# A change to a kernel

A Trainium2 kernel in raw Bass. Each change is traced through the code before it is run; then its result is given, and at the end why.

## The inputs

From the reference program:

~~~python
D_MODEL = 1024
BATCH = 1
SEQ = 512
DEPTH = 2
CHUNK = 64
MEM_LEN = 256
N_MIXERS = 2
N_A = (DEPTH + 1) // 2
N_B = DEPTH // 2
D_LRU = D_MODEL // 2
LRU_BLOCKS = 8
LRU_BLK = D_LRU // LRU_BLOCKS
CONV_WIDTH = 4
LRU_C = 8.0
FOX_HEADS = 8
FOX_HD = 64
FOX_WIDTH = FOX_HEADS * FOX_HD
Q_BLOCK = 128
XA_HEADS = 4
XA_HD = 128
XA_WIDTH = XA_HEADS * XA_HD
D_FF = 4 * D_MODEL
EPS = 1e-6
NEG_INF = -1e30
D_RWKV = D_MODEL // 2
HEAD_SIZE = 64
N_HEADS = D_RWKV // HEAD_SIZE
D_DECAY_LORA = max(32, int(round(1.8 * D_MODEL ** 0.5 / 32)) * 32)
D_AAA_LORA = max(32, int(round(1.8 * D_MODEL ** 0.5 / 32)) * 32)
D_MV_LORA = max(32, int(round(0.7 * D_MODEL ** 0.5 / 32)) * 32)
D_GATE_LORA = max(32, int(round(0.6 * D_MODEL ** 0.8 / 32)) * 32)
D_POOL = D_MODEL // 2
POOL_WINDOWS = (2, 4, 8, 16)
N_POOL_GROUPS = len(POOL_WINDOWS)
POOL_GROUP = D_POOL // N_POOL_GROUPS
D_FF_2 = ((8 * D_MODEL // 3 + 255) // 256) * 256
N_IN = N_SHIFT + D_POOL + 2 * D_MODEL
def setup_inputs(seed=0):
    out = dict(first_inputs(seed))
    for name, value in second_inputs(seed + 1).items():
        if name != "x":
            out[name + "_2"] = value
    return out
def setup_inputs(seed=0):
    import zlib
    import numpy as np
    out = dict(_drawn_inputs(seed))
    spreads = {}
    factors = {'norm_mem': 8.0,
     'xa_q_gain': 8.0,
     'xa_k_gain': 8.0,
     'b_rgate': 8.0,
     'b_igate': 8.0,
     'fox_q_gain': 8.0,
     'fox_k_gain': 8.0,
     'norm1_g_2': 3.423,
     'v_down_2': 5.148,
     'mu_v_2': 8.0,
     'w_up_2': 8.0,
     'a0_2': 8.0,
     'a_up_2': 3.713,
     'v0_2': 41.435,
     'v_up_2': 5.525,
     'k_k_2': 35.336,
     'k_a_2': 5.481,
     'r_k_2': 2.855,
     'lnx_g_2': 7.761,
     'lnx_b_2': 64.0,
     'pool_scale_2': 5.754,
     'norm2_g_2': 7.276}
    for name, (base, spread) in spreads.items():
        noise = np.random.default_rng([zlib.crc32(name.encode()), seed]).standard_normal(out[name].shape)
        drawn = base * np.exp(spread * noise) if base else spread * noise
        out[name] = __import__('jax').numpy.asarray(drawn.astype(out[name].dtype))
    for name, factor in factors.items():
        out[name] = (out[name] * factor).astype(out[name].dtype)
    return out
~~~

## The kernel

This version passes the check below. Parts that the changes do not touch are left out, as marked.

~~~python
from contextlib import ExitStack
import concourse.bass as bass
from concourse import mybir
F32 = mybir.dt.float32
F32R = mybir.dt.float32r
ALU = mybir.AluOpType
ACT = mybir.ActivationFunctionType
AX = mybir.AxisListType
P = 128
D = 1024
T = 512
KT = D // P
# ... lines 13 to 18 left out
HD = 64
XA_H = 4
CH = 64
# ... lines 22 to 33 left out
WIDE = SLAB + FOX_H
# ... lines 35 to 51 left out
    tiles = [
        [("norm_mix", 16), ("norm_mem", 16), ("norm_mlp", 16), ("conv_w", 16), ("conv_b", 4), ("b_rgate", 4),
         ("b_igate", 4), ("lru_lambda", 4), ("xa_q_gain", 2), ("xa_k_gain", 2), ("fox_q_gain", 1),
         ("fox_k_gain", 1), ("c_2", 8), ("final_g_2", 8), ("norm1_g_2", 16)],
        [("norm2_g_2", 16), ("w0_2", 8), ("a0_2", 8), ("v0_2", 4), ("k_k_2", 8), ("k_a_2", 8), ("r_k_2", 8),
         ("lnx_g_2", 8), ("lnx_b_2", 8), ("pool_scale_2", 8), ("mu_shift_2", 30),
# ... lines 58 to 60 left out
    at = {}
    for i, tile in enumerate(tiles):
        row = 0
# ... lines 64 to 68 left out
class Plan:
# ... lines 70 to 74 left out
        self.bank, self.turn = [], []
        self.ring, self.at, self.uses, self.kept = list(range(BANKS)), 0, [0] * BANKS, None
# ... lines 77 to 79 left out
        self.kept, self.ring, self.at = ring[0], ring[1:], 0
    def give_bank(self):
        self.ring, self.at, self.kept = self.ring[self.at:] + self.ring[:self.at] + [self.kept], 0, None
    def add(self, *key, kept=False):
        assert key not in self.job, key
        if kept:
            b = self.kept
        else:
            b = self.ring[self.at]
            self.at = (self.at + 1) % len(self.ring)
        self.bank.append(b)
        self.turn.append(self.uses[b])
        self.uses[b] += 1
        self.job[key] = self.n
        self.n += 1
    def pair(self, *key):
        for i in range(2):
            self.add(*key, i)
# ... lines 98 to 109 left out
        self.add(name, l, s, b, kept=kept)
# ... lines 111 to 115 left out
        self.add(name, l, s, b, x, kept=kept)
# ... lines 117 to 138 left out
    def walk(self):
# ... lines 140 to 195 left out
        for l in range(2):
# ... lines 197 to 219 left out
            self.pair("L", l, 0)
            self.pair("LT", l, 0)
            self.block("v2", l, 0, 1)
            for m in range(NT + 1):
                p = m - 1
                if m == NT:
                    self.give_bank()
                    self.pair("WU", l, p)
                    self.add("WT", l, p)
                    self.pair("Ark", l, p)
                    for c in state_chunks(p):
                        self.add("NH", l, p, c)
                    self.pair("Arb", l, p)
                    self.half_block("z", l, p // 2, p % 2, 0)
                    self.pair("S", l, p, 0)
                    self.half_block("z", l, p // 2, p % 2, 1)
                    self.pair("U", l, p)
                    self.pair("Y", l, p)
                    break
                for n in range(len(LEVELS)):
                    self.pair("LM", l, m, n)
                    self.pair("TR", l, m, n)
                    if m == 0 and n == 0:
# ... lines 243 to 248 stand in the diff
                        self.pair("WU", l, p)
                    if m and n == 1:
                        self.pair("NH", l, p)
                    if m and n == 2:
                        self.pair("Ark", l, p)
                        self.pair("Arb", l, p)
                    if m and n == 3:
                        self.pair("S", l, p, 1)
                        self.half_block("z", l, p // 2, p % 2, 0, kept=True)
                    if m == 0 and n == 4:
                        for t in range(4):
                            self.add("bon", l, t)
                    if n == 4:
                        for x in range(3):
                            self.add("tok", l, m, x)
                    self.pair("MLM", l, m, n)
                    if m and n == 0:
                        self.add("WT", l, p)
                    if m and n == 1:
                        self.pair("S", l, p, 0)
                    if m and n == 2:
                        self.pair("U", l, p)
                    if m and n == 3:
                        self.pair("Y", l, p)
                    if n == 4:
                        self.add("tok", l, m, 3)
                        self.pair("Akk", l, m)
                if m + 1 < NT:
                    self.pair("L", l, m + 1)
                    self.pair("LT", l, m + 1)
                self.pair("AkkV", l, m)
                self.pair("TF", l, m)
# ... lines 281 to 320 left out
    def step(self, ins):
        self.mark(ins)
        self.settle()
    def settle(self):
        self.eng.wait_ge(self.sem, self.n)
def program(nc, d, out):
    plan = Plan()
    J = plan.job
    VEC = vector_rows()
    ctx = ExitStack()
    with ctx:
# ... lines 332 to 335 left out
        psum = ctx.enter_context(nc.psum_tensor("psum", [P, BANKS, 512], F32))
# ... lines 337 to 343 left out
        ident = sb("ident", [P, P])
# ... lines 345 to 348 left out
        sum_64 = sb("sum_64", [P, P])
# ... lines 350 to 358 left out
        incl = sb("incl", [P, P])
# ... lines 360 to 391 left out
        mo = sb("mo", [P, 2 * KT * T])
# ... lines 393 to 400 left out
        def carve(buf, off, *shape):
            n = 1
            for x in shape:
                n *= x
            assert off + n <= buf.shape[1], (off, shape)
            v = buf[:, off:off + n]
            names = "abcd"[:len(shape)]
            if len(shape) == 1:
                return v
            return v.rearrange(f"p ({' '.join(names)}) -> p {' '.join(names)}",
                               **{k: s for k, s in zip(names, shape)})
        B = 4 * T
# ... lines 413 to 458 left out
        m_sq1, m_rs1 = carve(mo, B, 4, MEM), carve(mo, B + 4 * MEM, 4, MEM)
        R2, K2, A2, KK, BON = (carve(rest, (1 + i) * B, 4, T) for i in range(5))
# ... lines 461 to 463 left out
        HR = carve(rest, o + 2 * T + 4 * HD, T)
# ... lines 465 to 471 left out
        SG, C2, X1, X2 = (carve(mo, i * B, 4, T) for i in range(4))
        Q = 8 * P
        LT, MT, MM0, T1 = (carve(mo, i * T, 2, 4, CH) for i in range(4))
# ... lines 475 to 481 stand in the diff
        KhT = carve(mo, 7 * Q + T, T)
        HS = carve(mo, 7 * Q + T, 2, 4, HD)
        def ring_scratch(l):
            r = raw[:, 1 - plan.slab["g0", (l, 0), 0] % 2, :, :].rearrange("p k n -> p (k n)")
            wu = carve(r, 0, 8, P)
            return wu, wu[:, :, 0:HD], carve(r, Q, 4, P), [VU, carve(r, Q + T, T)]
        mixed = [K2[:, t, :] for t in range(4)] + [A2[:, t, :] for t in range(4)]
        Z = [K2[:, :, t * P:(t + 1) * P] for t in range(4)]
        pool_sum = carve(mo, 7 * Q, 2, T)
        o_val = carve(ho, 0, KT, T)
        o_tok = carve(mo, 0, NT, D)
        made = {}
        def S(name):
            if name not in made:
                made[name] = ctx.enter_context(nc.semaphore(name))
            return made[name]
# ... lines 498 to 518 left out
        def bank(job):
            return psum[:, plan.bank[job], :]
        def ready(eng, job, more=0):
            eng.wait_ge(written, job + 1 + more)
        def evacuated(eng, job, more=0):
            eng.wait_ge(bank_read[plan.bank[job]], plan.turn[job] + 1 + more)
# ... lines 525 to 542 left out
        def bc(m, n=4):
            return m.rearrange("p (a b) -> p a b", a=1).to_broadcast([P, n, m.shape[1]])
# ... lines 545 to 566 left out
        def _(sp):
# ... lines 568 to 570 left out
            for dst, src in vector_loads[0][1::2]:
                sp.dma_start(dst, src).then_inc(s_vec[0], 16)
            def cols(w):
                return w.rearrange("(k p) n -> p k n", p=P)
            def slab(g, src, K=KT, n=SLAB, more=0):
                if g >= 2:
                    sp.wait_ge(raw_used, g - 1 + more)
                dst = raw_wide[:, :, :] if n == WIDE else raw[:, g % 2, 0:K, 0:n]
                sp.dma_start(dst, src).then_inc(landed[g % 2], 16)
# ... lines 580 to 582 left out
            for l in range(2):
                if l == 0:
# ... lines 585 to 589 left out
                    for dst, src in vector_loads[1]:
                        sp.dma_start(dst, src).then_inc(s_vec[1], 16)
# ... lines 592 to 659 left out
        def _(pool):
# ... lines 661 to 704 left out
            q.step(pool.tensor_tensor(ident2[:, :], ident[:, 0:HD], ident[:, HD:P], ALU.add))
            q.step(pool.affine_select(out=strict, in_=blockm[:, 6, :], compare_op=ALU.is_gt, fill=0.0, base=0,
                                      pattern=[[1, P]], channel_multiplier=-1))
# ... lines 708 to 713 stand in the diff
                q.step(pool.affine_select(out=lvl2[:, i, :], in_=lvl2[:, i, :], compare_op=ALU.is_gt, fill=0.0, base=0,
                                          pattern=[[-1, P]], channel_multiplier=1))
            pool.tensor_tensor(lvl[:, :, :], lvl2[:, :, 0:CH], lvl2[:, :, CH:P], ALU.add).then_inc(s_const, 1)
# ... lines 717 to 753 left out
            for l in range(2):
# ... lines 755 to 757 left out
                for t in range(4) if l else ():
                    s = slice(t * P, (t + 1) * P)
                    pool.dma_start(VU[value_rows(t), s], d["v_up_2"][0, :, s]).then_inc(s_lora, 16)
                pool.wait_ge(S("bonus_in"), 4 * l + 4)
                pool.tensor_tensor(K2, K2, C2, ALU.mult).then_inc(S("rows_decayed"), 1)
                pool.tensor_tensor(R2, R2, X1, ALU.mult).then_inc(S("rows_decayed"), 1)
                pool.wait_ge(S("keys_decayed"), 2 * l + 2)
                pool.wait_ge(S("rows_decayed"), 2 * l + 2)
                pool.memset(MB, 0.0).then_inc(S("mb_zero"), 1)
                pool.wait_ge(S("values"), l + 1)
                pool.dma_start(GU[:, 0, :], d["g_up_2"][l, 0:P, :]).then_inc(s_lora, 16)
                for t in range(4):
                    s = slice(t * P, (t + 1) * P)
                    pool.dma_start(GU[gate_rows(l, t), 1, s], d["g_up_2"][l, P:P + 32, s]).then_inc(s_lora, 16)
# ... lines 772 to 774 left out
        def _(act):
# ... lines 776 to 790 left out
            def free(ins, job):
                ins.then_inc(bank_read[plan.bank[job]], 1)
# ... lines 793 to 831 left out
            def raw_hi(ni, gain, tiles):
                for t in tiles:
                    x_ready(act, ni, t)
                    act.activation(hh[:, t, :], xT[:, t, :], ACT.Copy, scale=gain(t)).then_inc(S("norm_hi"), 1)
# ... lines 836 to 843 left out
            def attention(name, l, units, base, parts, cols, o, between=None, fill=None):
                for i in range(units + STORE):
# ... lines 846 to 863 left out
                    if u >= 0:
                        j = J[name + "_o", l, u]
                        ready(act, j)
                        dst, src = o(u, bank(j))
                        act.activation(dst, src, ACT.Copy).then_inc(S("att_hi"), 1)
# ... lines 869 to 873 left out
            for dst, src in vector_loads[0][0::2]:
                act.dma_start(dst, src).then_inc(s_vec[0], 16)
            evacuated(act, J["vec", 0])
            for t in range(4):
                j = J["xT", t]
                ready(act, j)
                act.activation(hh[:, t, :], bank(j), ACT.Copy, scale=V("norm_mix", t)).then_inc(S("norm_hi"), 1)
# ... lines 881 to 891 left out
            act.activation(tk[:, 0, :], tk[:, 0, :], ACT.Sqrt, scale=1.0 / D, bias=epst[:, 0:1]).then_inc(S("x_root"), 1)
            act.activation(tiny[:, 1, 0:2], tiny[:, 0, 0:2], ACT.Sqrt, scale=1.0 / D, bias=epst[:, 0:1])\
               .then_inc(S("mem_root"), 1)
            for l in range(2):
                def mem_high(m):
                    for t in range(KT):
                        act.activation(memh[m][:, t, :], memT[:, t, :], ACT.Copy,
                                       scale=V("norm_mem", 8 * m + t)).then_inc(S("mem_hi"), 1)
# ... lines 900 to 903 left out
                if l == 0:
# ... lines 905 to 912 left out
                    act.activation(tiny[:, 3, 0:4], tiny[:, 2, 0:4], ACT.Exp, scale=-1.0).then_inc(S("lam_exp"), 1)
# ... lines 914 to 954 left out
                    act.activation(U[:, :, 0:T], RB, ACT.Tanh, scale=-1.0).then_inc(S("lru_tanh"), 1)
# ... lines 956 to 982 left out
                else:
# ... lines 984 to 996 left out
                    def turned(name, dst, gain):
                        for t in range(4):
                            j = J[name, t]
                            ready(act, j)
                            act.activation(dst[:, t, :], bank(j), ACT.Copy, scale=gain).then_inc(S("turned_hi"), 1)
# ... lines 1002 to 1017 left out
                    act.activation(fz[:, 1, :], fz[:, 1, :], ACT.Exp, scale=-1.0).then_inc(S("forget_exp"), 1)
# ... lines 1019 to 1123 left out
            for l in range(2):
# ... lines 1125 to 1172 left out
                act.activation(X1, C2, ACT.Exp, scale=-KAPPA).then_inc(S("decays"), 1)
                act.activation(SG, SG, ACT.Exp, scale=-KAPPA).then_inc(S("decays"), 1)
                act.wait_ge(S("decays"), 3 * l + 2)
                act.activation(C2, C2, ACT.Exp, scale=KAPPA).then_inc(S("decays"), 1)
# ... lines 1177 to 1181 left out
                WU, NU, WT, VT = ring_scratch(l)
                def token_major(m, x, dst):
                    j = J["tok", l, m, x]
                    ready(act, j)
                    free(act.activation(dst, bank(j), ACT.Copy), j)
                def four(j):
                    return bank(j)[:, 0:4 * CH].rearrange("p (t n) -> p t n", t=4)
                def turned_left(m):
                    for i in range(2):
                        j = J["LT", l, m, i]
                        ready(act, j)
                        free(act.activation(LT[:, i, :, :], four(j), ACT.Copy), j)
                def level(m, n):
                    for c in range(2):
                        j = J["TR", l, m, n, c]
                        ready(act, j)
                        free(act.activation(MT[:, c, :, :], four(j), ACT.Copy), j)
                def keys_and_values(m):
                    for c in range(2):
# ... lines 1201 to 1223 stand in the diff
                    free(act.activation(WT, bank(j).rearrange("p (j n) -> p j n", j=4), ACT.Copy), j)
                def state_inputs(m):
                    for c in state_chunks(m):
                        j = J["NH", l, m, c]
                        act.wait_ge(S("gs_made"), (2 * NT - 1) * l + 2 * m + c + 1)
                        p = bank(j).rearrange("p (x j n) -> p x j n", x=2, j=4)
# ... lines 1230 to 1235 left out
                def y_out(m):
                    for i in range(2):
# ... lines 1238 to 1240 left out
                        free(act.activation(R2[a:a + HD, :, m * P:(m + 1) * P],
# ... lines 1242 to 1245 left out
                for m in range(NT):
# ... lines 1247 to 1259 left out
                    if m == NT - 1:
                        hi(plan.slab["g0", (l, 0), 0])
# ... lines 1262 to 1267 stand in the diff
                        z_out(m - 1, 0)
                        y_out(m - 1)
# ... lines 1270 to 1272 left out
                    token_major(m, 0, KA[:, 0, :])
# ... lines 1274 to 1277 left out
                    token_major(m, 3, VT[m % 2])
# ... lines 1279 to 1292 left out
                for t in range(4):
                    act.activation(GQ[:, t, :], R2[:, t, :], ACT.Square).then_inc(S("gn_sq"), 1)
# ... lines 1295 to 1303 left out
                for t in range(4):
                    act.wait_ge(S("ya_gated"), 4 * l + t + 1)
                    act.activation(mh[:, t, :], R2[:, t, :], ACT.Copy).then_inc(S("ya_hi"), 1)
# ... lines 1307 to 1361 left out
                def final_values(tiles):
                    for t in tiles:
                        act.activation(o_val[:, t, :], xT[:, t, :], ACT.Copy, scale=V("final_g_2", t)).then_inc(S("final_val"), 1)
# ... lines 1365 to 1403 left out
        def _(dve):
            q = Seq(dve, S("dve_seq"))
            def free(ins, job):
                ins.then_inc(bank_read[plan.bank[job]], 1)
# ... lines 1408 to 1587 left out
            for l in range(2):
# ... lines 1589 to 1695 left out
                else:
# ... lines 1697 to 1710 left out
                    def turned(name, first, high, low, gain):
                        for t in range(4):
                            j = J[name, t]
                            dve.wait_ge(S("turned_hi"), first + t + 1)
                            free(dve.scalar_tensor_tensor(low[:, t, :], bank(j), gain, f32(high[:, t, :]),
                                                          ALU.mult, ALU.subtract), j)
# ... lines 1717 to 1855 left out
            for l in range(2):
# ... lines 1857 to 1883 left out
                for t in range(4):
                    dve.tensor_scalar(KK[:, t, :], K2[:, t, :], V("k_k_2", 4 * l + t), None, ALU.mult).then_inc(S("kk_raw"), 1)
# ... lines 1886 to 1895 left out
                dve.reciprocal(HR, HR).then_inc(S("kk_inv"), 1)
# ... lines 1897 to 1904 left out
                dve.tensor_tensor(A2, X2, KK, ALU.mult).then_inc(S("b_made"), 1)
                dve.wait_ge(S("b_made"), l + 1)
                dve.wait_ge(S("decays"), 3 * l + 3)
                dve.tensor_tensor(A2, A2, C2, ALU.mult).then_inc(S("keys_decayed"), 1)
# ... lines 1909 to 1917 left out
                WU, NU, WT, VT = ring_scratch(l)
                def keys_scaled():
# ... lines 1920 to 1922 left out
                    q.mark(dve.scalar_tensor_tensor(K2, X2, 1.0, K2, ALU.add, ALU.mult))
                    q.settle()
                def bonus_in(t):
                    dve.scalar_tensor_tensor(X2[:, t, :], R2[:, t, :], V("r_k_2", 4 * l + t), K2[:, t, :], ALU.mult, ALU.mult)\
                       .then_inc(S("bonus_in"), 1)
# ... lines 1928 to 1931 left out
                def bonus():
                    for t in range(4):
                        j = J["bon", l, t]
                        ready(dve, j)
                        free(dve.tensor_tensor(BON[:, t, :], bank(j), V2[:, t, :], ALU.mult), j)
                def p4(j):
                    return bank(j).rearrange("p (j n) -> p j n", j=4)
                def pc4(j):
                    return bank(j)[:, 0:4 * CH].rearrange("p (j n) -> p j n", j=4)
# ... lines 1941 to 1947 stand in the diff
                        ready(dve, j)
# ... lines 1949 to 1955 stand in the diff
                    for i in range(2):
                        j = J["S", l, m, c, i]
                        a = slice(HD * i, HD * i + HD)
# ... lines 1959 to 1965 left out
                def inverse_start(m):
                    for i in range(2):
                        j = J["L", l, m, i]
                        ready(dve, j)
                        free(dve.tensor_tensor(T1[:, i, :, :], pc4(j), bc(lvl[:, 0, :]), ALU.mult), j)
# ... lines 1971 to 2072 left out
                dve.reciprocal(HR, HR).then_inc(S("gn_inv"), 1)
                for t in range(7):
# ... lines 2075 to 2079 left out
                    if 1 <= t < 5:
                        evacuated(dve, J["gr", l, t - 1])
                        dve.tensor_tensor(R2[:, t - 1, :], R2[:, t - 1, :], BON[:, t - 1, :], ALU.add).then_inc(S("ya_gated"), 1)
# ... lines 2083 to 2204 left out
        def _(pe):
            todo = [0]
            def start(*key, c=0, jobs=0):
                j = J[key]
                assert j == todo[0], (key, j, todo)
                todo[0] += 1
                if plan.turn[j]:
                    pe.wait_ge(bank_read[plan.bank[j]], plan.turn[j] + (jobs // BANKS) * c)
                return bank(j)
            def done(ins):
                ins.then_inc(written, 1)
# ... lines 2216 to 2223 left out
            def idle_products(n, *key):
                p = ahead(*key)
                for _ in range(n):
                    pe.matmul(p[:, 0:P], ident[:, :], ident[:, :], start=True, stop=True)
# ... lines 2228 to 2376 left out
            for l in range(2):
# ... lines 2378 to 2432 left out
                else:
# ... lines 2434 to 2448 left out
                    def turned(name, src, slab):
                        for s in range(2):
                            for b in range(NT):
                                evacuated(pe, J[slab, l, s, b])
                        for t in range(4):
                            p = start(name, t)
                            for b in range(NT):
                                ins = pe.transpose(p[:, b * P:(b + 1) * P], src[:, b, t * P:(t + 1) * P], ident[:, :])
                            done(ins)
# ... lines 2458 to 2483 left out
                    half = [slice(0, HD), slice(HD, P)]
# ... lines 2485 to 2505 left out
                    def fox_values(j):
                        h, t = j // NT, j % NT
                        p = start("fox_o", l, j)
                        for i in range(2):
                            evacuated(pe, J["fox_t", l, j, i])
                        for k in range(t + 1):
                            for i in range(2):
                                c = (2 * h + i) * HD
                                ins = pe.matmul(p[half[i], 0:P], vtok[:, k, c:c + HD], f_a[:, (2 * j + i) % 4, k * P:(k + 1) * P],
                                                start=(k == 0), stop=(k == t))
                        done(ins)
                    def fox():
                        for t in range(4):
                            evacuated(pe, J["qT", t])
                        evacuated(pe, J["cum", 0])
# ... lines 2521 to 2526 stand in the diff
                            if j >= 3:
# ... lines 2528 to 2535 left out
                def xa_turn(i, p):
                    for k in range(MT_):
                        for s in range(2):
                            ins = pe.transpose(p[:, k * MEM + s * P:k * MEM + (s + 1) * P],
                                               a_p[:, i % RING, s * MEM + k * P:s * MEM + (k + 1) * P], ident[:, :])
# ... lines 2541 to 2573 left out
            for l in range(2):
# ... lines 2575 to 2605 left out
                half = [slice(0, HD), slice(HD, P)]
                def head_sums(p, src):
                    for t in range(4):
                        ins = pe.matmul(p[32 * t:32 * t + 32, :], hsum[:, :], src[:, t, :], start=True, stop=True)
                    return ins
                def head_factors(p, t):
                    a = slice(32 * t, 32 * t + 32)
                    return pe.matmul(p, hexp[a, :], HR[a, :], start=True, stop=True)
                WU, NU, WT, VT = ring_scratch(l)
# ... lines 2615 to 2617 left out
                done(head_sums(start("kn", l), X1))
                linear("r2", l, 1, h, only=0)
                pe.wait_ge(S("kk_inv"), l + 1)
                for t in range(4):
                    done(head_factors(start("kr", l, t), t))
                linear("r2", l, 1, h, only=1)
                linear("v2", l, 0, h, only=0)
# ... lines 2625 to 2639 stand in the diff
                    src = (KK, A2, K2, V2)[x]
                    if (m, x) == (0, 3):
                        pe.wait_ge(S("values"), l + 1)
                    p = start("tok", l, m, x)
                    for t in range(4):
                        part, left = p[:, t * P:(t + 1) * P], src[:, t, m * P:(m + 1) * P]
                        if x == 3:
                            ins = pe.matmul(part, left, cent[:, :], start=True, stop=True)
                        else:
                            ins = pe.transpose(part, left, ident[:, :])
                    done(ins)
                def keys_times_values(m):
# ... lines 2652 to 2655 left out
                    for t in range(4):
                        for i in range(2):
                            for c in range(2):
                                s = chunk[c]
                                ins = pe.matmul(p[c][s, head(i, t)], AK[s, i, t, :], VT[m % 2][s, head(i, t)], start=True, stop=True)
                                if (t, i) == (3, 1):
                                    done(ins)
                def squares_of(name, m, left, right):
                    p = [start(name, l, m, i) for i in range(2)]
                    for t in range(4):
                        for c in range(2):
                            for i in range(2):
                                a, s = half[i], slice(m * P + CH * c, m * P + CH * c + CH)
                                ins = pe.matmul(p[i][chunk[c], t * CH:(t + 1) * CH], left[a, t, s], right[a, t, s],
# ... lines 2670 to 2677 stand in the diff
                                ins = pe.matmul(p[c][half[i], t * CH:(t + 1) * CH], MM[m % 2][chunk[c], i, t, :], ident2[chunk[c], :],
                                                start=True, stop=True)
                                if (t, i) == (3, 1):
                                    done(ins)
                def level_left(m, n):
# ... lines 2683 to 2689 left out
                    for t in range(4):
                        for i in range(2):
                            for c in range(2):
                                ins = pe.matmul(p[c][half[i], t * CH:(t + 1) * CH], LT[chunk[c], i, t, :], MM[m % 2][chunk[c], i, t, :],
# ... lines 2694 to 2700 stand in the diff
                        evacuated(pe, J["TR", l, m, n, c])
                    p = [start("MLM", l, m, n, i) for i in range(2)]
                    for t in range(4):
                        for c in range(2):
                            for i in range(2):
                                ins = pe.matmul(p[i][chunk[c], t * CH:(t + 1) * CH], MT[half[i], c, t, :], T1[half[i], c, t, :],
                                                start=True, stop=True)
                                if (t, c) == (3, 1):
                                    done(ins)
# ... lines 2710 to 2736 stand in the diff
                        evacuated(pe, J["WU", l, m, i])
                    evacuated(pe, J["tok", l, m, 1])
# ... lines 2739 to 2741 left out
                    for t in range(4):
                        g = slice(t * HD, (t + 1) * HD)
                        w = slice(4 * HD + t * HD, 4 * HD + (t + 1) * HD)
                        for i in range(2):
                            for c in cs:
                                s = chunk[c]
                                pe.matmul(p[c][half[i], g], WU[s, 4 * i + t, 0:HD], BT[s, head(i, t)], start=True, stop=True)
                        for i in range(2):
                            for c in cs:
                                s = chunk[c]
                                pe.matmul(p[c][half[i], w], KhT[s, head(i, t)], VT[m % 2][s, head(i, t)], start=True, stop=False)
                        for i in range(2):
                            for c in cs:
                                s = chunk[c]
                                ins = pe.matmul(p[c][half[i], w], BT[s, head(i, t)], WU[s, 4 * i + t, HD:P],
# ... lines 2757 to 2759 left out
                def state_step(m, c):
# ... lines 2761 to 2765 left out
                    for t in range(4):
                        for i in range(2):
                            a = half[i]
                            ins = pe.matmul(p[i][a, t * HD:(t + 1) * HD], GS[a, c, t, :], ST[a, cc % 3, t, :], start=True, stop=True)
                            if t == 3:
                                done(ins)
                def values_new(m):
                    evacuated(pe, J["WT", l, m])
                    pe.wait_ge(S("state"), (4 * NT - 2) * l + 4 * m + 2)
                    p = [start("U", l, m, i) for i in range(2)]
                    for t in range(4):
                        for c in range(2):
                            for i in range(2):
                                a, s = half[i], chunk[c]
                                ins = pe.matmul(p[i][s, t * HD:(t + 1) * HD], WT[a, t, s], ST[a, (2 * m + c) % 3, t, :],
# ... lines 2781 to 2783 left out
                def outputs(m):
                    for i in range(2):
# ... lines 2786 to 2794 stand in the diff
                                a, x = half[i], t * P + CH * c
                                pe.matmul(p[i][a, x:x + CH], ST[a, (2 * m + c) % 3, t, :],
                                          R2[a, t, m * P + CH * c:m * P + CH * c + CH], start=False, stop=False)
                    for i in range(2):
# ... lines 2799 to 2809 stand in the diff
                    linear_part(("z", l, t // 2, t % 2, x), t % 2, h, slice(x * 2 * P, (x + 1) * 2 * P), range(a, b))
                squares_of("L", 0, KK, A2)
                squares_of("LT", 0, A2, KK)
                linear("v2", l, 0, h, only=1)
                for m in range(NT):
# ... lines 2815 to 2822 left out
                    if m:
                        solve_turned(m - 1)
# ... lines 2825 to 2834 left out
                        z_part(m - 1, 0, 0, 3)
                    level_left(m, 2)
# ... lines 2837 to 2844 stand in the diff
                    if m:
                        values_new(m - 1)
                        z_part(m - 1, 0, 3, 6)
# ... lines 2848 to 2853 stand in the diff
                    level_right(m, 3)
                    if m:
# ... lines 2856 to 2865 stand in the diff
                    level_right(m, 4)
                    tokens(m, 3)
                    squares_of("Akk", m, K2, KK)
                    if m + 1 < NT:
                        squares_of("L", m + 1, KK, A2)
                        squares_of("LT", m + 1, A2, KK)
# ... lines 2872 to 2874 left out
                        z_part(m - 1, 1, 0, 4 if m < NT - 1 else KT)
# ... lines 2876 to 2884 stand in the diff
                values_new(m)
# ... lines 2886 to 2896 left out
                done(head_sums(start("gvar", l), GQ))
# ... lines 2898 to 2989 left out
~~~

## The check

Each version is built for the chip and then run in the instruction-level simulator with its race detector on. The run must end, and the outputs must be finite and agree with the reference within bounds. A version can fail by a data race, a semaphore race, a deadlock, NaN or inf, wrong values, a read of memory that it has not written, or a refusal by the build. The simulator fills memory that was never written with NaN and refuses most reads of bytes that still belong to an earlier tile.

## Change 1, to the kernel above

~~~diff
--- before.py
+++ after.py
@@ -243,6 +243,7 @@
                         self.block("v2", l, 1, 0)
                     if m == 0 and n == 3:
                         self.block("v2", l, 1, 1, kept=True)
+                        self.add("bs", l)
                     if m >= 2 and n == 0:
                         self.half_block("z", l, (m - 2) // 2, (m - 2) % 2, 1, kept=True)
                     if m and n == 0:
@@ -475,7 +476,7 @@
         MB = carve(mo, 2 * Q, 8, P)
         MM = [MM0, carve(mo, 6 * T, 2, 4, CH)]
         AK = GS = carve(mo, 7 * T, 2, 4, CH)
-        AR, AB = carve(mo, 4 * Q, 8, P), carve(mo, 5 * Q, 8, P)
+        AR, AB = carve(mo, 4 * Q, 8, CH), carve(mo, 5 * Q, 8, CH)
         GQ = carve(mo, 4 * Q, 4, T)
         KA = carve(mo, 6 * Q, 2, T)
         BT = carve(mo, 7 * Q, T)
@@ -708,6 +709,7 @@
             q.step(pool.affine_select(out=incl[:, :], in_=blockm[:, 6, :], compare_op=ALU.is_ge, fill=0.0, base=0,
                                       pattern=[[1, P]], channel_multiplier=-1))
             q.step(pool.tensor_tensor(strict2[:, :], strict[:, 0:CH], strict[:, CH:P], ALU.add))
+            q.step(pool.tensor_tensor(incl[:, 0:CH], incl[:, 0:CH], incl[:, CH:P], ALU.add))
             for i in range(6):
                 q.step(pool.tensor_tensor(lvl2[:, i, :], blockm[:, i + 1, :], blockm[:, i, :], ALU.subtract))
             for i in range(6):
@@ -1201,23 +1203,23 @@
                         s = slice(CH * c, CH * c + CH)
                         j = J["AkkV", l, m, c]
                         ready(act, j)
-                        free(act.activation(KA[s, 1, :], bank(j)[s, :], ACT.Copy), j)
+                        free(act.activation(KA[s, 1, :], bank(j)[s, :], ACT.Copy, scale=-1.0), j)
                 def inverse(m):
-                    for i in range(2):
-                        j = J["TF", l, m, i]
+                    for c in range(2):
+                        j = J["TF", l, m, c]
                         ready(act, j)
-                        p = bank(j).rearrange("p (h n) -> p h n", h=4)
-                        for c in range(2):
-                            s = slice(CH * c, CH * c + CH)
-                            ins = act.activation(MB[s, 4 * i:4 * i + 4, s], p[0:CH, :, s], ACT.Copy)
+                        s = slice(CH * c, CH * c + CH)
+                        for i in range(2):
+                            ins = act.activation(MB[s, 4 * i:4 * i + 4, s], four(j)[HD * i:HD * i + HD], ACT.Copy)
                         free(ins, j)
                 def keys_values_solved(m):
-                    for i in range(2):
-                        j = J["WU", l, m, i]
+                    for c in range(2):
+                        j = J["WU", l, m, c]
                         ready(act, j)
                         p = bank(j).rearrange("p (j n) -> p j n", j=4)
-                        act.activation(WU[:, 4 * i:4 * i + 4, 0:HD], p[:, :, 0:HD], ACT.Copy)
-                        free(act.activation(WU[:, 4 * i:4 * i + 4, HD:P], p[:, :, HD:P], ACT.Copy, scale=-1.0), j)
+                        for i in range(2):
+                            ins = act.activation(WU[CH * c:CH * c + CH, 4 * i:4 * i + 4, :], p[HD * i:HD * i + HD], ACT.Copy)
+                        free(ins, j)
                 def keys_turned(m):
                     j = J["WT", l, m]
                     ready(act, j)
@@ -1262,6 +1264,9 @@
                     level(m, 2)
                     level(m, 3)
                     if m == 0:
+                        j = J["bs", l]
+                        ready(act, j)
+                        free(act.activation(HR, bank(j), ACT.Copy), j)
                         own_part("v2", 1, 1, c0 + 11, v_dst[:, 3, :])
                         hi(plan.slab["z", l, 1])
                     if m:
@@ -1941,7 +1946,7 @@
                 def masked(name, m, i, dst, mask):
                     j = J[name, l, m, i]
                     ready(dve, j)
-                    free(dve.tensor_tensor(dst[:, 4 * i:4 * i + 4, :], p4(j), bc(mask[:, :]), ALU.mult), j)
+                    free(dve.tensor_tensor(dst[:, 4 * i:4 * i + 4, :], pc4(j), bc(mask[:, :]), ALU.mult), j)
                 def keys_masked(m):
                     for i in range(2):
                         j = J["Akk", l, m, i]
@@ -1949,7 +1954,7 @@
                         free(dve.tensor_tensor(AK[:, i, :, :], pc4(j), bc(strict2[:, :]), ALU.mult), j)
                 def rows_masked(m, name, dst):
                     for i in range(2):
-                        masked(name, m, i, dst, incl)
+                        masked(name, m, i, dst, incl[:, 0:CH])
                 def state_step(m, c):
                     cc = 2 * m + c
                     evacuated(dve, J["NH", l, m, c])
@@ -2521,6 +2526,8 @@
                         for j in range(PAIRS + 3):
                             if j < PAIRS:
                                 fox_scores(j)
+                            if j in (8, 12):
+                                idle_products(7, "fox_t", l, j - 2, 0)
                             if 2 <= j < PAIRS + 2:
                                 fox_turn(j - 2, 0)
                                 fox_turn(j - 2, 1)
@@ -2625,15 +2632,6 @@
                 pe.wait_ge(S("keys_decayed"), 2 * l + 2)
                 half = [slice(0, HD), slice(HD, P)]
                 chunk = [slice(0, CH), slice(CH, P)]
-                def products(name, m, left, right):
-                    ms = slice(m * P, (m + 1) * P)
-                    p = [start(name, l, m, i) for i in range(2)]
-                    for t in range(4):
-                        for i in range(2):
-                            a = half[i]
-                            ins = pe.matmul(p[i][:, t * P:(t + 1) * P], left[a, t, ms], right[a, t, ms], start=True, stop=True)
-                            if t == 3:
-                                done(ins)
                 def head(i, t):
                     return slice((2 * t + i) * HD, (2 * t + i + 1) * HD)
                 def tokens(m, x):
@@ -2670,8 +2668,8 @@
                                                 start=True, stop=True)
                                 if (t, c) == (3, 1):
                                     done(ins)
-                def turned(m, n):
-                    p = [start("TR", l, m, n, c) for c in range(2)]
+                def turned(m, *name):
+                    p = [start(*name, c) for c in range(2)]
                     for t in range(4):
                         for i in range(2):
                             for c in range(2):
@@ -2694,7 +2692,7 @@
                                                 start=True, stop=True)
                                 if (t, i) == (3, 1):
                                     done(ins)
-                    turned(m, n)
+                    turned(m, "TR", l, m, n)
                 def level_right(m, n):
                     for c in range(2):
                         evacuated(pe, J["LM", l, m, n, c])
@@ -2710,27 +2708,28 @@
                 def inverse_turned(m):
                     for i in range(2):
                         evacuated(pe, J["MLM", l, m, len(LEVELS) - 1, i])
-                    for i in range(2):
-                        p = start("TF", l, m, i)
-                        for t in range(4):
-                            ins = pe.transpose(p[0:CH, t * P:(t + 1) * P], MM[m % 2][:, i, t, :], ident[:, :])
-                        done(ins)
+                    turned(m, "TF", l, m)
                 def solve(m):
                     for i in range(2):
                         evacuated(pe, J["TF", l, m, i])
                         evacuated(pe, J["AkkV", l, m, i])
                     evacuated(pe, J["tok", l, m, 0])
-                    for i in range(2):
-                        p = start("WU", l, m, i)
-                        for t in range(4):
-                            ins = pe.matmul(p[:, t * P:(t + 1) * P], MB[:, 4 * i + t, :], KA[:, :, head(i, t)], start=True, stop=True)
-                        done(ins)
+                    p = [start("WU", l, m, c) for c in range(2)]
+                    for t in range(4):
+                        for i in range(2):
+                            for c in range(2):
+                                s = chunk[c]
+                                ins = pe.matmul(p[c][half[i], t * P:(t + 1) * P], MB[s, 4 * i + t, s], KA[s, :, head(i, t)],
+                                                start=True, stop=True)
+                                if (t, i) == (3, 1):
+                                    done(ins)
                 def solve_turned(m):
                     p = start("WT", l, m)
                     for t in range(4):
-                        for i in range(2):
-                            ins = pe.matmul(p[half[i], t * P:(t + 1) * P], KA[:, 0, head(i, t)], MB[:, 4 * i + t, :],
-                                            start=True, stop=True)
+                        for c in range(2):
+                            for i in range(2):
+                                s, x = chunk[c], t * P + CH * c
+                                ins = pe.matmul(p[half[i], x:x + CH], KA[s, 0, head(i, t)], MB[s, 4 * i + t, s], start=True, stop=True)
                     done(ins)
                 def state_inputs(m):
                     for i in range(2):
@@ -2786,9 +2785,11 @@
                         evacuated(pe, J["Ark", l, m, i])
                     p = [start("Y", l, m, i) for i in range(2)]
                     for t in range(4):
-                        o = slice(t * P, (t + 1) * P)
-                        for i in range(2):
-                            pe.matmul(p[i][half[i], o], VT[m % 2][:, head(i, t)], AR[:, 4 * i + t, :], start=(t == 0), stop=False)
+                        for c in range(2):
+                            for i in range(2):
+                                s, x = chunk[c], t * P + CH * c
+                                pe.matmul(p[i][half[i], x:x + CH], VT[m % 2][s, head(i, t)], AR[s, 4 * i + t, :],
+                                          start=((t, c) == (0, 0)), stop=False)
                     for t in range(4):
                         for c in range(2):
                             for i in range(2):
@@ -2799,11 +2800,13 @@
                         evacuated(pe, J["U", l, m, i])
                         evacuated(pe, J["Arb", l, m, i])
                     for t in range(4):
-                        o = slice(t * P, (t + 1) * P)
-                        for i in range(2):
-                            ins = pe.matmul(p[i][half[i], o], NU[:, 4 * i + t, :], AB[:, 4 * i + t, :], start=False, stop=(t == 3))
-                            if t == 3:
-                                done(ins)
+                        for c in range(2):
+                            for i in range(2):
+                                s, x = chunk[c], t * P + CH * c
+                                ins = pe.matmul(p[i][half[i], x:x + CH], NU[s, 4 * i + t, :], AB[s, 4 * i + t, :],
+                                                start=False, stop=((t, c) == (3, 1)))
+                                if (t, c) == (3, 1):
+                                    done(ins)
                 def values_part(a, b):
                     linear_part(("v2", l, 1, 1), 1, h, slice(0, T), range(a, b))
                 def z_part(t, x, a, b):
@@ -2837,8 +2840,8 @@
                     if m == 0:
                         values_part(4, 5)
                     if m:
-                        products("Ark", m - 1, K2, R2)
-                        products("Arb", m - 1, A2, R2)
+                        squares_of("Ark", m - 1, K2, R2)
+                        squares_of("Arb", m - 1, A2, R2)
                     level_right(m, 2)
                     if m == 0:
                         values_part(5, 7)
@@ -2848,6 +2851,8 @@
                     level_left(m, 3)
                     if m == 0:
                         values_part(7, KT)
+                        pe.wait_ge(S("bonus_in"), 4 * l + 4)
+                        done(head_sums(start("bs", l), X2))
                     if m:
                         state_step(m - 1, 1)
                         z_part(m - 1, 0, 6, KT)
@@ -2856,10 +2861,9 @@
                         outputs(m - 1)
                     level_left(m, 4)
                     if m == 0:
+                        evacuated(pe, J["bs", l])
                         for t in range(4):
-                            pe.wait_ge(S("bonus_in"), 4 * l + t + 1)
-                            p = start("bon", l, t)
-                            done(pe.matmul(p, sum_64[:, :], X2[:, t, :], start=True, stop=True))
+                            done(head_factors(start("bon", l, t), t))
                         pe.wait_ge(S("rows_decayed"), 2 * l + 2)
                     for x in range(3):
                         tokens(m, x)
@@ -2876,9 +2880,9 @@
                 m = NT - 1
                 solve(m)
                 solve_turned(m)
-                products("Ark", m, K2, R2)
+                squares_of("Ark", m, K2, R2)
                 state_inputs(m)
-                products("Arb", m, A2, R2)
+                squares_of("Arb", m, A2, R2)
                 linear_half("z", l, m // 2, h, m % 2, 0, 2 * P)
                 state_step(m, 0)
                 linear_half("z", l, m // 2, h, m % 2, 1, 2 * P)
~~~

### Trace

1. Hunks in order.
- Plan: a single job `("bs", l)` follows the kept `v2` block at m=0, n=3. Later ring jobs move by one bank.
- `AR`, `AB`: 8×64 columns at 4Q and 5Q, formerly 8×128.
- Pool: `incl[:, 0:CH]` becomes the sum of both halves.
- ACT: the AkkV copy is negated; `inverse` and `keys_values_solved` go by chunk; a new copy of bank `bs` into `HR`.
- DVE: `masked` reads 256 columns through `pc4`, with a 64-wide mask.
- PE: idle products in fox; `products` removed; `turned` takes a name; TF, WU, WT, Y, Ark and Arb are split by chunk; `bs` is added and `bon` is made from `HR`.

2. Does the plan's order match PE? The assertion is `j == todo[0]`. In the walk at m=0, n=3 the order is LM, TR, kept v2, bs, MLM. PE runs `level_left(m, 3)`, `values_part(7, KT)`, bs, `level_right(m, 3)`. Earlier `values_part` calls precede the job's place in the walk, so the v2 job must be consumed by the last part; `z_part(m - 1, 0, 6, KT)` stands in the same place for z. Then bon×4 comes after LM and TR of n=4, before the tok jobs, as in the walk. The key `("bs", l)` has the same two elements at `add`, `J` and `start`. The order agrees.

3. Who evacuates bs? ACT, after level 3: `ready(act, j)`, then `free(act.activation(HR, bank(j), ...), j)`. PE's `evacuated(pe, J["bs", l])` stands after `level_left(m, 4)`. ACT must have finished level(0,3), whose TR is issued before bs. After its copy, ACT turns to v2 part 1,1, already issued by PE. No wait there depends on a later PE job.

4. Can PE's earlier wait `S("bonus_in"), 4 * l + 4` lock? It now stands before level_right(0,3), where it was before the bon jobs. It would lock if DVE issued `bonus_in(3)` after its evacuation of MLM(0,3). The DVE call sites of `bonus_in` lie in lines left out, 1971 to 2072. This cannot be closed from print and remains a risk.

5. Is X2 intact when bs reads it? B=2048 and Q=1024, so X2 covers columns 6144 to 8191 of `mo`, that is 6Q to 8Q. KA (6Q) and BT (7Q) lie on it. KA is first written after `ready` on tok(0,0), which follows bs on PE, and matmuls complete in program order. The AR region is old X1 and MB is old C2; neither is read by bs.

6. Is HR free? The last earlier readers are the `kr` products, issued before bs on PE, so ACT's write after `ready` follows them. DVE's `reciprocal(HR, HR)` precedes `kk_inv`, which PE waited for. The next user is the group norm, after the bon products. `head_sums` writes partitions 32t to 32t+31 for t=0..3, all 128 rows and 512 columns, so every HR byte is written. `head_factors` reads `hexp[a]`, `HR[a]`, as for `kr`. Whether hsum with hexp equals `sum_64` rests on constants left out; the norm use suggests a plain sum followed by an expansion. Other tensors over HR's columns in `rest` are in lines left out.

7. Masks. `squares_of` puts `left[a,t,s]`ᵀ `right[a,t,s]` at `p[i][chunk[c], t*CH:...]`, a 64×64 block per t. For c=1 the mask needed is incl[64:128, 64:128]. `strict2` adds halves in the same way, which is right when off-diagonal blocks are zero; blockm[:,6,:] is the source of both. The in-place add has exactly equal input and output addresses, each Q7 core works on its own partitions, and `q.step` waits. Another reader of the full `incl` would be harmed; none is printed. The DVE operands are [128,4,64] on all sides.

8. Inverse. `turned(m, "TF", l, m)` gives p[c][half[i], t*64...] = MM[chunk c, i, t]ᵀ. ACT copies `four(j)[HD*i:HD*i+HD]` to `MB[s, 4i:4i+4, s]`, 64×4×64 each side. The old transpose put the same block there. `MM` is guarded by the MLM waits. Start partitions are 0 or 64, and the removed copy already moved p[0:CH] to partitions 64 up.

9. Solve, sign and WU. For c=0, i=1, t=0 the product is MB[0:64,4,0:64]ᵀ KA[0:64,:,head(1,0)], with output 64 rows × 128 columns at partitions 64 to 127 of p[0]. ACT copies that half to `WU[0:64, 4:8, :]`. The negation moved from WU's upper half to KA's plane 1, so WU's values are unchanged. `solve_turned` reads only KA plane 0. `state_inputs` waits for both WU jobs; U follows it on PE, so a DVE reader after `ready` on U sees both chunk copies.

10. Accumulation in Y. start holds at (t, c) == (0, 0) for each i and clears the bank on the quadrants of half[i]. Later columns have clear bits and are overwritten, then added to by ST and NU. Each column x gets one VT product, one ST and one NU, the VT and NU products over its own chunk. The old full product had zeros off the diagonal, so the sums are equal. `done` runs at (3,1) once per i, two in all for the pair.

11. Do row tiles meet in a bank? In `solve` bank p[c] takes rows of chunk c only. In `solve_turned` the one bank gets, for half[0], rows 0 to 63 (c=0) and then rows 64 to 127 (c=1). Y does likewise: bank p[i], partitions half[i], from both row tiles. The Trainium skill warns that different row tiles writing one bank and quadrant at the same time collide on silicon, and leaves the keeping apart to software. No semaphore stands between c=0 and c=1. One other-half matmul lies between them, which is not a guard.

12. Does that settle the check? The skill also states that MATMULs start and complete in program order and PSUM writes land in issue order, so the values are ordered on one queue. The collision is one of overlap in time, and nothing printed shows whether the race detector tracks row tiles within PE. It is a real hazard on the chip and the chief doubt here.

13. Remaining places. WAR on AR: Ark(m) is issued after outputs(m-1) on PE. KA, MB and WU writes follow PE jobs that follow the old reads. Idle products use `ahead` on `("fox_t", l, j - 2, 0)` with j=8 and 12, so keys 6 and 10, the pair `fox_turn` fills next with fresh starts. No printed caller of `products` remains.

14. Weighing. The arithmetic, plan order and buffer lifetimes close. First among the doubts is the row-tile sharing of WT and Y banks (a PSUM conflict), then the moved bonus wait (deadlock), then an unseen reader of `incl` (wrong values). The riskiest new access is the HR write and its read by bon, closed by `evacuated(pe, J["bs", l])`. The forecast is a narrow pass, with B the likeliest failure.

Verdict before the run: it passes the check (chance of passing: 57 in 100).

### Result

The version failed with a data race.

~~~text
PsumBankConflict: PSUM bank conflict (core 0): PE WRITE(psum) and the earlier PE WRITE(psum) both use PSUM bank 3, partitions 0-31, and nothing orders them: the earlier instruction is PE instruction #6325 and engine PE is only synchronized with PE instructions through #6292. PSUM collision: two Tensor Engine matmuls from different row tiles (stationary operands at SBUF partitions 0 and 64, tiling mode 64x64) write the same PSUM bank quadrant (partitions 0-63 and 0-63) without ordering. The PE array runs different row tiles of one tiling mode concurrently; on trn2 this is NRT error 1004 (PSUM_COLLISION) at 4 or more fp32 columns per matmul and silently wrong sums at 1-2 columns.
Prior Instruction I-15612 :  PE Matmult wait:S[bank_read3]>=60 out=[dt.float32@psum_set+1536:[[4096, 64], [1, 64]]] in=[dt.float32@mo_set+2048:[[8192, 64], [1, 64]], dt.float32@mo_set+6144:[[8192, 64], [1, 64]]] start_tensor_calc=True stop_tensor_calc=True tile_size=(64, 64) tile_position=(0, 0) 
Current Instruction I-15614 :  PE Matmult out=[dt.float32@psum_set+1600:[[4096, 64], [1, 64]]] in=[dt.float32@mo_set+526400:[[8192, 64], [1, 64]], dt.float32@mo_set+530432:[[8192, 64], [1, 64]]] start_tensor_calc=True stop_tensor_calc=True tile_size=(64, 64) tile_position=(64, 0) 
~~~

## Trying a fix

Step 11 found this. Bank 3 is `solve_turned`'s WT: I-15612 (tile position 0, column 0) and I-15614 (64, column 64) are t=0, i=0, with c=0 and c=1. Its Y finding needs a semaphore between row tiles; MB's zeros permit full-row WT products.

~~~diff
--- before.py
+++ after.py
@@ -2727,8 +2727,7 @@
                     p = start("WT", l, m)
                     for t in range(4):
-                        for c in range(2):
-                            for i in range(2):
-                                s, x = chunk[c], t * P + CH * c
-                                ins = pe.matmul(p[half[i], x:x + CH], KA[s, 0, head(i, t)], MB[s, 4 * i + t, s], start=True, stop=True)
+                        for i in range(2):
+                            ins = pe.matmul(p[half[i], t * P:(t + 1) * P], KA[:, 0, head(i, t)], MB[:, 4 * i + t, :],
+                                            start=True, stop=True)
                     done(ins)
                 def state_inputs(m):
@@ -2786,9 +2785,8 @@
                     p = [start("Y", l, m, i) for i in range(2)]
                     for t in range(4):
-                        for c in range(2):
-                            for i in range(2):
-                                s, x = chunk[c], t * P + CH * c
-                                pe.matmul(p[i][half[i], x:x + CH], VT[m % 2][s, head(i, t)], AR[s, 4 * i + t, :],
-                                          start=((t, c) == (0, 0)), stop=False)
+                        for i in range(2):
+                            s, x = chunk[i], t * P + CH * i
+                            pe.matmul(p[i][half[i], x:x + CH], VT[m % 2][s, head(i, t)], AR[s, 4 * i + t, :],
+                                      start=(t == 0), stop=False)
                     for t in range(4):
                         for c in range(2):
@@ -2801,11 +2799,20 @@
                         evacuated(pe, J["Arb", l, m, i])
                     for t in range(4):
-                        for c in range(2):
-                            for i in range(2):
-                                s, x = chunk[c], t * P + CH * c
-                                ins = pe.matmul(p[i][half[i], x:x + CH], NU[s, 4 * i + t, :], AB[s, 4 * i + t, :],
-                                                start=False, stop=((t, c) == (3, 1)))
-                                if (t, c) == (3, 1):
-                                    done(ins)
+                        for i in range(2):
+                            s, x = chunk[i], t * P + CH * i
+                            ins = pe.matmul(p[i][half[i], x:x + CH], NU[s, 4 * i + t, :], AB[s, 4 * i + t, :],
+                                            start=False, stop=False)
+                            if t == 3:
+                                ins.then_inc(S("y_rows"), 1)
+                    pe.wait_ge(S("y_rows"), 2 * (NT * l + m) + 2)
+                    for t in range(4):
+                        for i in range(2):
+                            s, x = chunk[1 - i], t * P + CH * (1 - i)
+                            pe.matmul(p[i][half[i], x:x + CH], VT[m % 2][s, head(i, t)], AR[s, 4 * i + t, :],
+                                      start=False, stop=False)
+                            ins = pe.matmul(p[i][half[i], x:x + CH], NU[s, 4 * i + t, :], AB[s, 4 * i + t, :],
+                                            start=False, stop=(t == 3))
+                            if t == 3:
+                                done(ins)
                 def values_part(a, b):
                     linear_part(("v2", l, 1, 1), 1, h, slice(0, T), range(a, b))
~~~

WT uses one full-row tile again. Each Y bank first takes only row tile `half[i]`, ST products included; the other tile starts after `y_rows`, raised twice per call and counted 2 * (NT * l + m) + 2. Each bank still has one start, and its later products accumulate. New risks are one more semaphore against the limit and a miscount. The moved `bonus_in` wait and unseen readers of `incl` remain open, so a pass is likelier than not. Chance of passing: 75 in 100.

The patched version passed the check.

The pass confirms that full-row WT products and the `y_rows` wait clear the conflict (not run on a chip); neither hunk was tested alone. It cures the fault. Given up are WT's split and, in Y, any overlap across that wait. The one wait counts both banks, so the second row tile of each bank also waits for the other bank's first one. "Its Y finding needs a semaphore": full-row products over zero-padded 8×128 `AR` and `AB`, as before the change, would serve too.

## Why change 1 failed

The rule is in the message and agrees with the Trainium skill's PSUM page: matmuls from different row tiles of one tiling mode must not write one bank and quadrant at once, and software must order them.

Before the change, the WT products and the VT and NU products of Y contracted all 128 rows, with zeros off the diagonal.

A chip would meet error 1004: each matmul here writes 64 fp32 columns (not run).

The trace in hindsight. Step 11 found the exact lines and the Y twin. Step 12 then discounted them, using the statement that PSUM writes land in issue order. That statement does not cover concurrent row tiles: the same PSUM page records 1004 for two TensorE writes from different row tiles, and the tensor engine page describes tiles overlapping with starts about 4 ns apart. Asking what the detector tracks assumed leniency that nothing printed supported.

The printed code showed the contrast. `squares_of` and `turned` place each contraction half in its own bank, `p[i]` or `p[c]`; `solve_turned` had a single `p`, and nothing waits inside its loops. Step 14 ranked this first yet forecast a pass. Its other two doubts, the bonus wait and the folded `incl`, remain in the patched version and did no harm in its run.

To carry over. Wherever matmuls of one tiling mode use different row tiles, as when a 128-row matmul is split into 64-row halves, check that no bank and quadrant receives products of two row tiles without a wait or an explicit drain between them. Program order on TensorE does not supply that order across row tiles.
